# A change to a kernel

A Trainium2 kernel in Tile. Each change is traced through the code before it is run; then its result is given, and at the end why.

## The inputs

From the reference program:

~~~python
D_MODEL = 2048
BATCH = 1
SEQ = 512
DEPTH = 1
DEC_BATCH = 8
DEC_SEQ = 4
PAST_LEN = 4096
PAGE_SIZE = 128
E_CONV = D_MODEL // 2
CONV_W = 3
E_SSM = D_MODEL // 2
GROUP = 16
N_GROUPS = E_SSM // GROUP
P_STATE = 64
N_HEADS = 4
HEAD_DIM = D_MODEL // 8
E_ATTN = N_HEADS * HEAD_DIM
MEM_LEN = 256
N_BRANCH = 3
N_IN = 4 * E_CONV + 2 * E_SSM + 2 * E_ATTN + N_BRANCH * D_MODEL
EPS = 1e-6
kernel_name = "hybrid_conv_s5_memxattn_decode_step"
_drawn_inputs = setup_inputs
def setup_inputs(seed: int = 0) -> dict:
    key = jax.random.key(seed)
    ks = jax.random.split(key, 32)
    f = jnp.float32
    nrm = lambda k, shape, s: jax.random.normal(k, shape, f) * s
    lam_im0 = math.pi * jnp.arange(P_STATE, dtype=f)
    return {
        'x_prompt': nrm(ks[0], (BATCH, SEQ, D_MODEL), 1.0),
        'x_sample': nrm(ks[1], (DEC_BATCH, DEC_SEQ, D_MODEL), 1.0),
        'mem_prompt': nrm(ks[2], (BATCH, MEM_LEN, D_MODEL), 1.0),
        'cache_mem_k': nrm(ks[3], (DEPTH, DEC_BATCH, MEM_LEN, N_HEADS, HEAD_DIM), 1.0),
        'cache_mem_v': nrm(ks[4], (DEPTH, DEC_BATCH, MEM_LEN, N_HEADS, HEAD_DIM), 1.0),
        'state_conv': nrm(ks[5], (DEPTH, DEC_BATCH, CONV_W - 1, E_CONV), 0.5),
        'state_ssm_re': nrm(ks[6], (DEPTH, DEC_BATCH, N_GROUPS, P_STATE), 0.5),
        'state_ssm_im': nrm(ks[7], (DEPTH, DEC_BATCH, N_GROUPS, P_STATE), 0.5),
        'norm_g': 1.0 + nrm(ks[8], (DEPTH, D_MODEL), 0.02),
        'mem_norm_g': 1.0 + nrm(ks[9], (DEPTH, D_MODEL), 0.02),
        'w_in': nrm(ks[10], (DEPTH, D_MODEL, N_IN), D_MODEL ** -0.5),
        'conv_w': nrm(ks[11], (DEPTH, CONV_W, E_CONV), CONV_W ** -0.5),
        'w_conv_out': nrm(ks[12], (DEPTH, E_CONV, D_MODEL), E_CONV ** -0.5),
        'ssm_lambda_re': -0.5 + nrm(ks[13], (DEPTH, N_GROUPS, P_STATE), 0.01),
        'ssm_lambda_im': lam_im0 + nrm(ks[14], (DEPTH, N_GROUPS, P_STATE), 0.01),
        'ssm_log_dt': jax.random.uniform(ks[15], (DEPTH, N_GROUPS), f, math.log(1e-3), math.log(1e-1)),
        'ssm_b_re': nrm(ks[16], (DEPTH, N_GROUPS, P_STATE, GROUP), GROUP ** -0.5),
        'ssm_b_im': nrm(ks[17], (DEPTH, N_GROUPS, P_STATE, GROUP), GROUP ** -0.5),
        'ssm_c_re': nrm(ks[18], (DEPTH, N_GROUPS, GROUP, P_STATE), P_STATE ** -0.5),
        'ssm_c_im': nrm(ks[19], (DEPTH, N_GROUPS, GROUP, P_STATE), P_STATE ** -0.5),
        'ssm_d': 1.0 + nrm(ks[20], (DEPTH, E_SSM), 0.1),
        'w_glu_a': nrm(ks[21], (DEPTH, E_SSM, D_MODEL), E_SSM ** -0.5),
        'w_glu_b': nrm(ks[22], (DEPTH, E_SSM, D_MODEL), E_SSM ** -0.5),
        'w_mem_k': nrm(ks[23], (DEPTH, D_MODEL, E_ATTN), D_MODEL ** -0.5),
        'w_mem_v': nrm(ks[24], (DEPTH, D_MODEL, E_ATTN), D_MODEL ** -0.5),
        'w_attn_out': nrm(ks[25], (DEPTH, E_ATTN, D_MODEL), E_ATTN ** -0.5),
        'w_out': nrm(ks[26], (DEPTH, D_MODEL, D_MODEL), D_MODEL ** -0.5),
        'final_norm_g': 1.0 + nrm(ks[27], (D_MODEL,), 0.02),
    }
def setup_inputs(seed=0):
    import zlib
    import numpy as np
    out = dict(_drawn_inputs(seed))
    spreads = {}
    factors = {'mem_norm_g': 7.656, 'ssm_lambda_re': 16.311, 'ssm_d': 5.037, 'final_norm_g': 7.97}
    for name, (base, spread) in spreads.items():
        noise = np.random.default_rng([zlib.crc32(name.encode()), seed]).standard_normal(out[name].shape)
        drawn = base * np.exp(spread * noise) if base else spread * noise
        out[name] = __import__('jax').numpy.asarray(drawn.astype(out[name].dtype))
    for name, factor in factors.items():
        out[name] = (out[name] * factor).astype(out[name].dtype)
    return out
~~~

## The kernel

This version passes the check below. Parts that the changes do not touch are left out, as marked.

~~~python
from contextlib import ExitStack
import concourse.bass as bass
import concourse.tile as tile
from concourse import mybir
from concourse.masks import make_identity
F32 = mybir.dt.float32
F32R = mybir.dt.float32r
I32 = mybir.dt.int32
AF = mybir.ActivationFunctionType
ALU = mybir.AluOpType
AX = mybir.AxisListType
PSUM = bass.MemoryType.PSUM
DRAM = bass.MemoryType.DRAM
EPS = 1e-6
MAGIC = 12582912.0
D = 2048
E = 1024
T = 544
NH = 272
TP = 512
Q = 8
G = 64
def hybrid_step_kernel(
    tc, x_prompt, x_sample, mem_prompt, cache_mem_k, cache_mem_v, state_conv,
    state_ssm_re, state_ssm_im, norm_g, mem_norm_g, w_in, conv_w, w_conv_out,
    lam_re, lam_im, log_dt, b_re, b_im, c_re, c_im, ssm_d, w_glu_a, w_glu_b,
    w_mem_k, w_mem_v, w_attn_out, w_out, final_norm_g,
    y_prompt, y_sample, new_k, new_v, new_conv_p, new_re_p, new_im_p,
    new_conv_s, new_re_s, new_im_s,
):
    nc = tc.nc
    W_IN = w_in[0]
    V, S, P = nc.vector, nc.scalar, nc.gpsimd
    ctx = ExitStack()
    with ctx:
        const = ctx.enter_context(tc.tile_pool(name="const", bufs=1))
        small = ctx.enter_context(tc.tile_pool(name="small", bufs=6))
# ... lines 38 to 48 stand in the diff
        ys_d = dram.tile([E, T], F32, name="ys_d")
        cv_d = dram.tile([E, T], F32, name="cv_d")
        od_d = dram.tile([E, T], F32, name="od_d")
        gz_d = dram.tile([E, T], F32, name="gz_d")
        gt_d = dram.tile([3, 8, 128, 2, T], F32, name="gt_d")
        kd = dram.tile([16, G, 128], F32, name="kd")
        ident = const.tile([128, 128], F32, name="ident")
        make_identity(nc, ident)
        cw_n = const.tile([56, 128], F32, name="cw_n")
        S.dma_start(out=cw_n[0:24], in_=conv_w[0].rearrange("w (k p) -> (w k) p", p=128))
        S.dma_start(out=cw_n[24:40], in_=norm_g[0].rearrange("(k p) -> k p", p=128))
        S.dma_start(out=cw_n[40:56], in_=mem_norm_g[0].rearrange("(k p) -> k p", p=128))
        cw = const.tile([128, 56], F32, name="cw")
        warm = const.tile([128, 1], F32, name="warm")
        def sqrt_table():
            S.activation(warm, ident[:, 0:1], AF.Sqrt)
        sqrt_table()
        def auxt(name="aux"):
            return aux.tile([128, 512], F32, name=name, tag="aux")
        ct_ps = auxt()
        nc.tensor.transpose(ct_ps[:, :56], cw_n, ident[:56, :56])
        V.tensor_copy(cw, ct_ps[:, :56])
        def split(hi, lo, src):
            S.activation(hi, src, AF.Copy)
# ... lines 73 to 85 stand in the diff
        later = []
        rate = [1]
        def tick(n=None):
            if later:
                later.pop(0)()
            for _ in range(n or rate[0]):
                while bg:
                    try:
                        next(bg[0])
                        break
                    except StopIteration:
                        bg.pop(0)
        def flush():
            while later:
                later.pop(0)()
        def proj(w, col0, rh, rl, nk):
            ps = [ws["mm"].tile([128, 2, 512], F32, name="mmps") for _ in range(2)]
            for blk, hi, lo in stream(w, col0, nk):
                for m in range(2):
                    for q in range(4):
                        kt = blk * 4 + q
                        lh = hi[:, q, m * 128:(m + 1) * 128]
                        ll = lo[:, q, m * 128:(m + 1) * 128]
                        for n in range(2):
                            nc.tensor.matmul(ps[m][:, n, :NH], lh, rh(kt, n),
                                             start=(kt == 0), stop=False)
                        for n in range(2):
                            nc.tensor.matmul(ps[m][:, n, :NH], lh, rl(kt, n),
                                             start=False, stop=False)
                        for n in range(2):
                            nc.tensor.matmul(ps[m][:, n, :NH], ll, rh(kt, n),
                                             start=False, stop=(kt == nk - 1))
                tick()
            return [p[:, :, :NH] for p in ps]
        def two(ap):
            return ap.rearrange("p (n t) -> p n t", n=2)
        def norm_rows(xr, junk, rows, how="act"):
            ss = small.tile([128, 1], F32, name="ss")
            c = {"act": D, "dve": 0, "both": D // 2}[how]
            if c:
                S.activation(junk[:rows, :c], xr[:rows, :c], AF.Square, accum_out=ss[:rows])
            if c < D:
                s2 = small.tile([128, 1], F32, name="ss2") if c else ss
                V.scalar_tensor_tensor(out=junk[:rows, c:], in0=xr[:rows, c:], scalar=1.0,
                                       in1=xr[:rows, c:], op0=ALU.mult, op1=ALU.mult,
                                       accum_out=s2[:rows])
# ... lines 132 to 139 left out
        def rstd_of(ss, rows):
            m = small.tile([128, 1], F32, name="ms")
            V.tensor_scalar(m[:rows], ss[:rows], 1.0 / D, EPS, op0=ALU.mult, op1=ALU.add)
# ... lines 143 to 151 left out
        def transpose_rows(xrs, hi, lo, g0):
            n = len(xrs)
            per = 4 // n
            for kq in range(16 // per):
# ... lines 156 to 161 left out
                for k in range(per):
                    kt = kq * per + k
                    src = pt[:, k * n * 128:(k + 1) * n * 128]
                    g = cw[:, g0 + kt:g0 + kt + 1]
                    S.activation(hi[:, kt, 0:n * 128], src, AF.Copy, scale=g)
                    V.scalar_tensor_tensor(out=lo[:, kt, 0:n * 128], in0=src, scalar=g,
                                           in1=hi[:, kt, 0:n * 128].bitcast(F32),
                                           op0=ALU.mult, op1=ALU.subtract)
        xs = ExitStack()
        xpool = xs.enter_context(tc.tile_pool(name="xpool", bufs=1, side="right", reuse_waits="tile"))
        xh = xpool.tile([128, 16, T], F32R, name="xh")
        xl = xpool.tile([128, 16, T], F32R, name="xl")
# ... lines 174 to 182 left out
        with tc.tile_pool(name="prep", bufs=1, reuse_waits="tile") as prep:
            xrs = [prep.tile([128, D], F32, name=f"xr{i}") for i in range(5)]
            for i in (0, 4, 1, 2, 3):
                load_rows(xrs[i], i)
            for i, how in ((0, "both"), (4, "act"), (1, "both"), (2, "both"), (3, "both")):
                junk = prep.tile([128, D], F32, name="junk", bufs=5)
# ... lines 189 to 196 left out
            split(xh[:, :, TP:T], xl[:, :, TP:T], xd)
            transpose_rows(xrs[:4], xh, xl, 24)
        with tc.tile_pool(name="scp", bufs=1, side="right", reuse_waits="tile") as scp:
# ... lines 200 to 207 left out
        def xrh(kt, n):
            return xh[:, kt, n * NH:(n + 1) * NH]
        def xrl(kt, n):
            return xl[:, kt, n * NH:(n + 1) * NH]
        def s5_work():
            s5s = ExitStack()
            s5t = s5s.enter_context(tc.tile_pool(name="s5t", bufs=1, reuse_waits="tile"))
# ... lines 215 to 217 left out
            with tc.tile_pool(name="par", bufs=1, reuse_waits="tile") as par:
                def pt(name, shape=(G, 64), dt=F32):
                    return par.tile(list(shape), dt, name=name)
# ... lines 221 to 248 left out
                dt_, _ = exp_acc(ld, "dt", (G, 1))
# ... lines 250 to 279 left out
                for _ in range(2):
# ... lines 281 to 285 left out
                PR = pt("PR", (G, 10, 2, 64))
                yield
                PI = pt("PI", (G, 10, 2, 64))
# ... lines 289 to 317 left out
                def cmul(k, i, j):
                    ar, ai = PR[:, 8 - i, 0, :], PI[:, 8 - i, 1, :]
                    br, bi = PR[:, 8 - j, 0, :], PI[:, 8 - j, 1, :]
                    V.tensor_mul(t1, ar, br)
# ... lines 322 to 324 left out
                    V.tensor_mul(t2, ai, br)
# ... lines 326 to 333 left out
                def tab(dst, src, i0, n):
                    pp = auxt()
                    for i in range(n):
                        nc.tensor.transpose(pp[:, i * G:(i + 1) * G],
                                            src[:, i0 + i].rearrange("g r p -> g (r p)"),
# ... lines 339 to 347 left out
            s5 = s5s.enter_context(tc.tile_pool(name="s5", bufs=1, reuse_waits="tile"))
# ... lines 349 to 357 left out
            c0 = cn[0].rearrange("p (q r s) -> p q r s", r=2, s=64)
            c1 = cn[1].rearrange("p (q r s) -> p q r s", r=2, s=64)
            S.dma_start(out=c0[:, :, 0, :], in_=c_re[0].rearrange("g c p -> (g c) p").rearrange("(q r) p -> r q p", r=128))
            S.dma_start(out=c0[:, :, 1, :], in_=c_im[0].rearrange("g c p -> (g c) p").rearrange("(q r) p -> r q p", r=128))
            P.tensor_scalar(c1[:, :, 0, :], c0[:, :, 1, :], -1.0, None, op0=ALU.mult)
            P.tensor_copy(c1[:, :, 1, :], c0[:, :, 0, :])
            P.tensor_copy(c0[:, :, 1, :], c1[:, :, 0, :])
            yield
            for dst, src in ((Cx, cn[0]), (Cs, cn[1])):
                for hf in range(2):
                    pp = auxt()
                    for q in range(4):
                        nc.tensor.transpose(pp[:, q * 128:(q + 1) * 128],
                                            src[:, (hf * 4 + q) * 128:(hf * 4 + q + 1) * 128], ident)
                    V.tensor_copy(dst[:, hf * 512:(hf + 1) * 512], pp)
            bx = slot("bx")
            bs = slot("bs")
            for (o0, src) in ((0, b_re), (64, b_im)):
                S.dma_start(out=v3(bx[o0:o0 + 64]), in_=src[0].rearrange("g p c -> p g c"))
# ... lines 377 to 409 left out
            for q in range(4):
                r = slice(32 * q, 32 * q + 32)
# ... lines 412 to 452 left out
            def load_u(hf):
                gs = slice(32 * hf, 32 * hf + 32)
                for t in range(Q):
                    nc.sync.dma_start(out=U[16 * t:16 * t + 16, gs, 8:72], in_=su_v[:, gs, t * 64:(t + 1) * 64])
                    if t < 4:
                        src = su_v[:, gs, TP + t * 8:TP + t * 8 + 8]
                        nc.sync.dma_start(out=U[16 * t:16 * t + 16, gs, 0:8], in_=src)
                        nc.sync.dma_start(out=U[16 * (t + 4):16 * (t + 4) + 16, gs, 72:80], in_=src)
                    if t % 4 == 3:
                        yield
            for ct in range(8):
# ... lines 464 to 471 left out
                for hf in range(2):
                    pp = auxt()
                    for q in range(4):
                        g = hf * 4 + q
                        nc.tensor.transpose(pp[:, q * 128:(q + 1) * 128],
                                            ab[:, g * 128:(g + 1) * 128], ident)
                    S.copy(bt[:, hf * 512:(hf + 1) * 512], pp)
                for hf in range(2):
                    px = auxt()
                    for q in range(4):
                        g = hf * 4 + q
                        nc.tensor.matmul(px[:, q * 72:(q + 1) * 72], bt[:, g * 128:(g + 1) * 128],
                                         U[:, g0 + g, 8:80], start=True, stop=True)
                    gg = g0 + hf * 4
# ... lines 486 to 525 left out
            for ct in range(8):
# ... lines 527 to 534 left out
                for hf in range(2):
                    py = auxt()
                    for q in range(4):
                        g = hf * 4 + q
# ... lines 539 to 542 left out
                    gg = g0 + hf * 4
                    S.copy(U[:, gg:gg + 4, 0:72], py[:, :288].rearrange("p (g j) -> p g j", j=72))
                if ct % 4 == 3:
                    gs = slice(8 * (ct - 3), 8 * (ct + 1))
# ... lines 547 to 552 left out
            s5s.close()
            yield
        at = {}
        def mem_work():
            ats = ExitStack()
            ap1 = ats.enter_context(tc.tile_pool(name="ap1", bufs=1, reuse_waits="tile"))
            o_all = ap1.tile([128, 8, T], F32, name="o_all")
            qd = ap1.tile([128, 8, 32], F32, name="qd")
            mts = ExitStack()
            mtp = mts.enter_context(tc.tile_pool(name="mtp", bufs=1, reuse_waits="tile"))
# ... lines 563 to 565 left out
            with tc.tile_pool(name="mprep", bufs=1, reuse_waits="tile") as prep:
                mrs = []
                for i in range(2):
                    xr = prep.tile([128, D], F32, name=f"mr{i}")
                    S.dma_start(out=xr, in_=mem_prompt[0, i * 128:(i + 1) * 128, :])
                    junk = prep.tile([128, D], F32, name="mjunk")
                    norm_rows(xr, junk, 128)
                    mrs.append(xr)
                transpose_rows(mrs, mth, mtl, 40)
            at.update(ats=ats, mts=mts, o_all=o_all, qd=qd, mth=mth, mtl=mtl)
        su_done = []
        bg.append(s5_work())
        rate[0] = 2
        with tc.tile_pool(name="sup", bufs=3, side="right", reuse_waits="tile") as sup:
            for p in range(4):
                ps = proj(W_IN, 4 * E + p * 256, xrh, xrl, 16)
                for m in range(2):
                    su_t = sup.tile([128, T], F32, name="su_t")
# ... lines 584 to 586 left out
                if p % 2:
                    su_done.append(p)
        rate[0] = 1
        cvs = ExitStack()
        cvp = cvs.enter_context(tc.tile_pool(name="cvp", bufs=2, side="right", reuse_waits="tile"))
        ncT = cvp.tile([128, 8, 18], F32, name="ncT", bufs=1)
        bg.append(mem_work())
        for p in range(4):
            psc = proj(W_IN, E + p * 256, xrh, xrl, 16)
            ccs = []
            for m in range(2):
                cc = cvp.tile([128, T], F32, name="cc")
                S.copy(two(cc), psc[m])
                ccs.append(cc)
            psh = proj(W_IN, 2 * E + p * 256, xrh, xrl, 16)
            cvo = []
            for m in range(2):
# ... lines 604 to 610 left out
                cv = cvp.tile([128, T], F32, name="cv")
                cvo.append(cv)
                def taps(ct=ct, v=v, vd=vd, cv=cv):
# ... lines 614 to 619 left out
                    for src, sh, o0, n in ((v, 64, 0, TP), (vd, 8, TP, 32)):
                        dst = cv[:, o0:o0 + n]
                        V.tensor_scalar(dst, src[:, 0:n], cw[:, ct:ct + 1], None, op0=ALU.mult)
                        for w in (1, 2):
                            V.scalar_tensor_tensor(out=dst, in0=src[:, w * sh:w * sh + n],
                                                   scalar=cw[:, 8 * w + ct:8 * w + ct + 1], in1=dst,
                                                   op0=ALU.mult, op1=ALU.add)
                later.append(taps)
# ... lines 628 to 632 left out
            for m in range(2):
                ct = 2 * p + m
                sg = cvp.tile([128, T], F32, name="sg")
                S.activation(two(sg), psz[m], AF.Sigmoid)
                V.tensor_mul(two(sg), psz[m], two(sg))
                P.tensor_mul(cvo[m], cvo[m], sg)
                P.dma_start(out=cv_d[ct * 128:(ct + 1) * 128, :], in_=cvo[m])
        ncr = cvp.tile([18, E], F32, name="ncr", tag="row4", bufs=1)
        for hf in range(2):
            pp = auxt()
            for q in range(4):
                nc.tensor.transpose(pp[:18, q * 128:(q + 1) * 128], ncT[:, hf * 4 + q, :], ident)
            V.tensor_copy(ncr[:, hf * 512:(hf + 1) * 512], pp[:18, :])
        P.dma_start(out=new_conv_p[0, 0], in_=ncr[0:2])
        for r in range(2):
            P.dma_start(out=new_conv_s[0, :, r, :], in_=ncr[2 + 8 * r:10 + 8 * r])
        cvs.close()
        tick(1000)
# ... lines 651 to 659 left out
        ap2s = ExitStack()
        ap2 = ap2s.enter_context(tc.tile_pool(name="ap2", bufs=1, reuse_waits="tile"))
        def head_work(hd, qh, ql, kn, vn):
# ... lines 663 to 667 left out
            kh = ap2.tile([128, 2, 256], F32R, name="kh")
            kl = ap2.tile([128, 2, 256], F32R, name="kl")
            split(kh, kl, kT.rearrange("p (a b) -> p a b", a=2))
            vh = ap2.tile([128, 2, 256], F32R, name="vh")
            vl = ap2.tile([128, 2, 256], F32R, name="vl")
            split(vh, vl, vn)
            yield
            p_ts = []
            for lp in range(2):
                sc = auxt()
                for lt in (2 * lp, 2 * lp + 1):
                    scv = sc[:, (lt % 2) * 256:(lt % 2) * 256 + 256]
                    i = 0
                    for dt in range(2):
                        for a, b in ((qh, kh), (qh, kl), (ql, kh)):
# ... lines 683 to 687 left out
                    p_ts.append(p_t)
# ... lines 689 to 691 left out
            for mt in range(2):
# ... lines 693 to 696 left out
                split(ph[:, mt, :], pl[:, mt, :], pT)
# ... lines 698 to 708 left out
        for hd in range(4):
            ps = proj(W_IN, 6 * E + hd * 256, xrh, xrl, 16)
            qh = ap2.tile([128, 2, T], F32R, name="qh")
            ql = ap2.tile([128, 2, T], F32R, name="ql")
            for m in range(2):
                split(two(qh[:, m, :]), two(ql[:, m, :]), ps[m])
                V.tensor_copy(qd[:, hd * 2 + m, :], ps[m][:, 1, 240:272])
            kv = []
            for w, nm, dst in ((w_mem_k[0], "k", new_k), (w_mem_v[0], "v", new_v)):
                ps = ws["mm"].tile([128, 2, 512], F32, name="mmps")
                for blk, hi, lo in stream(w, hd * 256, 16):
                    for mt in range(2):
                        for q in range(4):
                            kt = blk * 4 + q
# ... lines 723 to 725 left out
                            nc.tensor.matmul(o, lh, hi[:, q, :], start=(kt == 0), stop=False)
                            nc.tensor.matmul(o, lh, lo[:, q, :], start=False, stop=False)
                            nc.tensor.matmul(o, ll, hi[:, q, :], start=False, stop=(kt == 15))
                    tick()
# ... lines 730 to 732 left out
                kv.append(nat)
            bg.append(head_work(hd, qh, ql, kv[0], kv[1]))
        def decode_work():
            ap2s.close()
            mts.close()
            with tc.tile_pool(name="ap3", bufs=1, reuse_waits="tile") as ap3:
                kbs, vbs = {}, {}
                def load(d, src, b, name):
                    if b < 8:
                        t = ap3.tile([128, 2, 1024], F32, name=name, bufs=2)
                        P.dma_start(out=t, in_=src[0, b].rearrange("(t p) h d -> p t (h d)", p=128))
# ... lines 744 to 763 left out
                for b in range(8):
# ... lines 765 to 778 left out
                    if prev is not None:
# ... lines 780 to 784 left out
                softmax_rows(sc[:, 0:256], p_t)
                yield
                pp = auxt()
                for mt in range(2):
                    nc.tensor.transpose(pp[:, mt * 128:(mt + 1) * 128], p_t[:, mt * 128:(mt + 1) * 128], ident)
                ppv = pp[:, :256].rearrange("p (t x) -> p t x", t=2)
                for b in range(8):
                    V.tensor_copy(PM[:, b, :, b::8], ppv[:, :, b::8])
                yield
                po = auxt("dpo")
                for b in range(8):
                    vb = vbs.pop(b)
                    for mt in range(2):
                        for hd in range(4):
                            nc.tensor.matmul(po[32 * hd:32 * hd + 32, 0:256], PM[:, b, mt, 32 * hd:32 * hd + 32],
                                             vb[:, mt, hd * 256:(hd + 1) * 256], start=(b == 0 and mt == 0),
                                             stop=(b == 7 and mt == 1))
                    load(vbs, cache_mem_v, b + 2, "vb")
                    if b % 2:
                        yield
                od = ap3.tile([128, 256], F32, name="od")
                V.tensor_copy(od, po[:, 0:256])
                pp = auxt()
                for dt in range(2):
                    nc.tensor.transpose(pp[:, dt * 128:(dt + 1) * 128], od[:, dt * 128:(dt + 1) * 128], ident)
                ov = o_all.rearrange("p (h t) l -> p t h l", t=2)
                V.tensor_copy(ov[:, :, :, TP:T], pp[:, :256].rearrange("p (t h l) -> p t h l", t=2, h=4))
        bg.append(decode_work())
        rate[0] = 2
        with tc.tile_pool(name="azp", bufs=2, side="right", reuse_waits="tile") as azp:
            gzd = azp.tile([128, 8, 32], F32, name="gzd", bufs=1)
            for p in range(4):
                ps = proj(W_IN, 7 * E + p * 256, xrh, xrl, 16)
                for m in range(2):
                    ct = 2 * p + m
                    gz = azp.tile([128, T], F32, name="gz")
                    S.activation(two(gz), ps[m], AF.Sigmoid)
                    V.tensor_mul(two(gz), ps[m], two(gz))
                    P.tensor_copy(gzd[:, ct, :], gz[:, TP:T])
                    P.tensor_mul(o_all[:, ct, 0:TP], o_all[:, ct, 0:TP], gz[:, 0:TP])
            tick(1000)
            V.tensor_mul(o_all[:, :, TP:T], o_all[:, :, TP:T], gzd)
        for ct in range(8):
            S.dma_start(out=od_d[ct * 128:(ct + 1) * 128, :], in_=o_all[:, ct, :])
        ats.close()
# ... lines 830 to 868 stand in the diff
                    P.tensor_mul(st, st, sg)
                    S.activation(sg, st, AF.Square)
                    V.tensor_scalar(sg, sg, 0.044715, 1.0, op0=ALU.mult, op1=ALU.add)
                    P.tensor_mul(sg, sg, st)
                    S.activation(sg, sg, AF.Sigmoid, scale=1.5957691216057308)
                    V.tensor_mul(st, st, sg)
                    S.dma_start(out=gz_d[ct * 128:(ct + 1) * 128, :], in_=st)
# ... lines 876 to 906 stand in the diff
                for k in range(8):
                    for a, t in ((hi, th), (hi, tl), (lo, th)):
                        nc.tensor.matmul(ps, a[:, k, :], t[:, k, :], start=new and i == 0, stop=i == 23,
                                         skip_group_check=not new)
                        i += 1
            s1 = ssm.tile([128, 8, 128], F32, name="sum1")
            pa = psA.tile([128, 512], F32, name="pA")[:, :NH]
            V.tensor_add(s1, a21, a22)
            product(pa, 1, a11, True)
            S.copy(o[0][:, :NH], pa)
            pb = psB.tile([128, 512], F32, name="pB")[:, :NH]
            product(pb, 5, s1, True)
            S.copy(o[1][:, NH:], pb)
            P.tensor_sub(a21, a11, a21)
            V.tensor_sub(a11, s1, a11)
            product(pa, 6, a11, False)
            S.copy(o[0][:, NH:], pa)
            V.tensor_sub(s1, a12, a11)
            product(pb, 3, s1, False)
            V.tensor_add(o[0][:, NH:], pb, o[0][:, NH:])
            product(pa, 7, a21, False)
            V.tensor_add(o[1][:, NH:], pa, o[1][:, NH:])
            pc = psB.tile([128, 512], F32, name="pB")[:, :NH]
            product(pc, 2, a12, True)
# ... lines 931 to 938 stand in the diff
                S.activation(sg[:, 0, :], sg[:, 0, :], AF.Sigmoid)
                S.activation(sg[:, 1, NH:], sg[:, 1, NH:], AF.Sigmoid)
                P.dma_start(out=gt_d[br, jp], in_=sg)
# ... lines 942 to 1004 stand in the diff
                    i = 0
                    for k in range(4):
                        for a, t in ((hi, th), (hi, tl), (lo, th)):
                            nc.tensor.matmul(ps[s], a[:, k, s * 128:(s + 1) * 128], t[:, k, :],
                                             start=new and i == 0, stop=i == 11, skip_group_check=not new)
                            i += 1
            bank = lambda pool, nm: [pool.tile([128, 512], F32, name=nm)[:, :NH] for _ in range(2)]
            t0, t1 = slice(0, NH), slice(NH, T)
            s1 = bp.tile([128, 4, 256], F32, name="bsum")
            pa = bank(pbA, "pbA")
            V.tensor_add(s1, a21, a22)
            product(pa, 1, a11, True)
            for s in range(2):
                S.copy(o[s][:, t0], pa[s])
            pb = bank(pbB, "pbB")
            product(pb, 5, s1, True)
            for s in range(2):
                S.copy(o[2 + s][:, t1], pb[s])
            P.tensor_sub(a21, a11, a21)
            V.tensor_sub(a11, s1, a11)
            product(pa, 6, a11, False)
            for s in range(2):
                S.copy(o[s][:, t1], pa[s])
            V.tensor_sub(s1, a12, a11)
            product(pb, 3, s1, False)
            for s in range(2):
                V.tensor_add(o[s][:, t1], pb[s], o[s][:, t1])
            product(pa, 7, a21, False)
            for s in range(2):
                V.tensor_add(o[2 + s][:, t1], pa[s], o[2 + s][:, t1])
            pc = bank(pbB, "pbB")
            product(pc, 2, a12, True)
            for s in range(2):
                V.tensor_add(o[s][:, t0], pc[s], o[s][:, t0])
            tick()
            product(pa, 4, a22, False)
            for s in range(2):
                S.copy(o[2 + s][:, t0], pa[s])
            tick()
# ... lines 1044 to 1050 stand in the diff
        def outs():
# ... lines 1052 to 1078 stand in the diff
            sg = gate(1, q)
            for m in range(4):
                V.tensor_mul(sg[m], o[m], sg[m])
            o = outs()
            winograd2(w_glu_b[0], q * 512, Fz, o)
            for m in range(4):
                S.activation(o[m], o[m], AF.Sigmoid)
# ... lines 1086 to 1101 stand in the diff
            return ml[kt][:, n * NH:(n + 1) * NH]
        sqrt_table()
        for i in range(5):
            load_rows(yt[i], i)
        fg = fin.tile([128, D], F32, name="fg")
        S.dma_start(out=fg, in_=final_norm_g.partition_broadcast(128))
        ssp = fin.tile([128, 5, 8], F32, name="ssp")
        wlp = ctx.enter_context(tc.tile_pool(name="wlp", bufs=4, reuse_waits="tile"))
        yp_v = y_prompt[0].rearrange("(j t) d -> t j d", t=Q)
        ys_o = y_sample.rearrange("b l d -> l b d")
        def rows_of(i):
            return 128 if i < 4 else 32
        def residual(jp, tiles, oT):
            for i in tiles:
                rows = rows_of(i)
                pp = auxt()
                for m in range(2):
                    nc.tensor.transpose(pp[:rows, m * 128:(m + 1) * 128],
                                        oT[m][:, i * 128:i * 128 + rows], ident)
                yv = yt[i][:rows, jp * 256:(jp + 1) * 256]
                V.tensor_add(yv, pp[:rows, 0:256], yv)
                sq = fin.tile([128, 256], F32, name="sq", bufs=2)
                S.activation(sq[:rows], yv, AF.Square, accum_out=ssp[:rows, i, jp:jp + 1])
                P.tensor_mul(yv, yv, fg[:rows, jp * 256:(jp + 1) * 256])
        def finish(tiles):
            for i in tiles:
                rows = rows_of(i)
                ss = small.tile([128, 1], F32, name="ss")
                V.reduce_sum(out=ss[:rows], in_=ssp[:rows, i, :], axis=AX.X)
                r = rstd_of(ss, rows)
                if i % 2:
                    S.mul(yt[i][:rows], yt[i][:rows], r[:rows, 0:1])
                else:
                    V.tensor_scalar(yt[i][:rows], yt[i][:rows], r[:rows, 0:1], None, op0=ALU.mult)
                if i < 4:
                    for s in range(2):
                        nc.sync.dma_start(out=yp_v[2 * i + s], in_=yt[i][64 * s:64 * s + 64])
                else:
                    for l in range(4):
                        S.dma_start(out=ys_o[l], in_=yt[i][8 * l:8 * l + 8])
        for jp in range(7):
            ps = proj(w_out[0], jp * 256, mrh, mrl, 16)
            oT = [fin.tile([128, T], F32, name="oT", bufs=4) for _ in range(2)]
            for m in range(2):
                S.copy(two(oT[m]), ps[m])
            residual(jp, range(5), oT)
        blocks = list(stream(w_out[0], 7 * 256, 16, wlp))
        ps = [ws["mm"].tile([128, 2, 512], F32, name="mmps") for _ in range(2)]
        oT = [fin.tile([128, T], F32, name="oT", bufs=4) for _ in range(2)]
        for n in range(2):
            for m in range(2):
                for blk, hi, lo in blocks:
                    for q in range(4):
                        kt = blk * 4 + q
                        lh = hi[:, q, m * 128:(m + 1) * 128]
                        ll = lo[:, q, m * 128:(m + 1) * 128]
                        o = ps[m][:, n, :NH]
# ... lines 1159 to 1161 left out
                (S.copy if m else V.tensor_copy)(oT[m][:, n * NH:(n + 1) * NH], ps[m][:, n, :NH])
# ... lines 1163 to 1174 left out
def kernel(**inputs):
# ... lines 1176 to 1182 left out
    for name in _INS:
        a = _np.ascontiguousarray(inputs[name])
        arrays[f"in_{name}_dram"] = a
        args.append(nc.dram_tensor(f"in_{name}_dram", a.shape, _mybir.dt.from_np(a.dtype), kind="ExternalInput").ap())
    for i, (shape, dtype) in enumerate(_OUTS):
        dt = _mybir.dt.from_np(_np.dtype(dtype))
        args.append(nc.dram_tensor(f"out_{i}_dram", shape, dt, kind="ExternalOutput").ap())
# ... lines 1190 to 1192 left out
    return tuple(r.results[0][f"out_{i}_dram"] for i in range(len(_OUTS)))
~~~

## The check

Each version is built for the chip and then run in the instruction-level simulator with its race detector on. The run must end, and the outputs must be finite and agree with the reference within bounds. A version can fail by a data race, a semaphore race, a deadlock, NaN or inf, wrong values, a read of memory that it has not written, or a refusal by the build. The simulator fills memory that was never written with NaN and refuses most reads of bytes that still belong to an earlier tile. Tile gives a tile its slot at its first write; tiles of one tag take their slots in the order in which the code first writes them, while other ready work may be reordered; a deadlock over slots is found when the kernel is built.

## Change 1, to the kernel above

~~~diff
--- before.py
+++ after.py
@@ -38,11 +38,22 @@
         dram = ctx.enter_context(tc.tile_pool(name="dram", bufs=1, space=DRAM))
         aux = ctx.enter_context(tc.tile_pool(name="aux", bufs=4, space=PSUM, side="right"))
         ws = {}
+        wraw = ctx.enter_context(tc.tile_pool(name="wraw", bufs=4, reuse_waits="tile"))
+        whl = ctx.enter_context(tc.tile_pool(name="whl", bufs=2, reuse_waits="tile"))
+        def rings(raw=(), hl=()):
+            ws.update(rawr=[wraw] * 4 + list(raw), hlr=[whl] * 2 + list(hl), nr=0, nh=0)
+        rings()
+        def raw_tile():
+            t = ws["rawr"][ws["nr"] % len(ws["rawr"])].tile([128, 1024], F32, name="raw")
+            ws["nr"] += 1
+            return t
+        def hl_tiles():
+            p = ws["hlr"][ws["nh"] % len(ws["hlr"])]
+            ws["nh"] += 1
+            return p.tile([128, 1024], F32R, name="whi"), p.tile([128, 1024], F32R, name="wlo")
         def open_std():
             st = ws["st"] = ExitStack()
             ctx.callback(st.close)
-            ws["raw"] = st.enter_context(tc.tile_pool(name="wraw", bufs=4, reuse_waits="tile"))
-            ws["hl"] = st.enter_context(tc.tile_pool(name="whl", bufs=2, reuse_waits="tile"))
             ws["mm"] = st.enter_context(tc.tile_pool(name="mm", bufs=2, space=PSUM, reuse_waits="tile"))
         open_std()
         su_d = dram.tile([E, T], F32, name="su_d")
@@ -73,13 +84,16 @@
             V.tensor_sub(lo, src, hi.bitcast(F32))
         def stream(w, col0, nk, pool=None):
             for b in range(nk // 4):
-                raw = ws["raw"].tile([128, 4, 256], F32, name="raw")
+                raw = raw_tile().rearrange("p (k n) -> p k n", k=4)
                 nc.sync.dma_start(
                     out=raw,
                     in_=w[b * 512:(b + 1) * 512, col0:col0 + 256].rearrange(
                         "(k p) n -> p k n", p=128))
-                hi = (pool or ws["hl"]).tile([128, 4, 256], F32R, name="whi")
-                lo = (pool or ws["hl"]).tile([128, 4, 256], F32R, name="wlo")
+                if pool:
+                    hi, lo = (pool.tile([128, 1024], F32R, name=n) for n in ("whi", "wlo"))
+                else:
+                    hi, lo = hl_tiles()
+                hi, lo = (t.rearrange("p (k n) -> p k n", k=4) for t in (hi, lo))
                 split(hi, lo, raw)
                 yield b, hi, lo
         bg = []
@@ -830,39 +844,53 @@
         xts = ExitStack()
         xtp = xts.enter_context(tc.tile_pool(name="xtp", bufs=1, side="right", reuse_waits="tile"))
         XT = {n: (xtp.tile([128, 8, NH], F32R, name=f"xth{n}"), xtp.tile([128, 8, NH], F32R, name=f"xtl{n}"))
-              for n in (4, 5, 6)}
+              for n in (6, 5, 4)}
         blk = lambda kh, n: tuple(x[:, 8 * kh:8 * kh + 8, n * NH:(n + 1) * NH] for x in (xh, xl))
         XT[1], XT[7], XT[2], XT[3] = blk(0, 0), blk(0, 1), blk(1, 0), blk(1, 1)
         szs = ExitStack()
-        szp = szs.enter_context(tc.tile_pool(name="szp", bufs=2, reuse_waits="tile"))
+        szf = szs.enter_context(tc.tile_pool(name="szf", bufs=2, reuse_waits="tile"))
+        szp = szs.enter_context(tc.tile_pool(name="szp", bufs=4, reuse_waits="tile"))
         def factors():
-            for c in range(4):
+            fs = []
+            def adds(c):
                 k2 = slice(2 * c, 2 * c + 2)
                 f = []
-                for n, e in ((1, P), (7, V), (3, P), (2, V)):
-                    t = szp.tile([128, 2, NH], F32, name=f"f{n}", bufs=4 if n == 7 else 2)
-                    e.tensor_add(t, XT[n][0][:, k2].bitcast(F32), XT[n][1][:, k2].bitcast(F32))
+                for n in (1, 7, 3, 2):
+                    t = (szp if n == 7 else szf).tile([128, 2, NH], F32, name=f"f{n}")
+                    P.tensor_add(t, XT[n][0][:, k2].bitcast(F32), XT[n][1][:, k2].bitcast(F32))
                     f.append(t)
-                yield
-                b11, b12, b22, b21 = f
-                V.tensor_sub(b11, b12, b11)
+                fs.append((k2, *f))
+            def subs(c):
+                k2, b11, b12, b22, b21 = fs[c]
+                P.tensor_sub(b11, b12, b11)
                 P.tensor_sub(b12, b22, b12)
-                V.tensor_sub(b22, b22, b11)
+                P.tensor_sub(b22, b22, b11)
                 P.tensor_sub(b21, b21, b22)
-                yield
                 f7.append((b12, k2))
+            def splits(c):
+                k2, b11, b12, b22, b21 = fs[c]
                 for n, t in ((5, b11), (6, b22), (4, b21)):
                     split(XT[n][0][:, k2], XT[n][1][:, k2], t)
+            for c in range(5):
+                if c < 4:
+                    adds(c)
+                    yield
+                if c:
+                    splits(c - 1)
+                    yield
+                if c < 4:
+                    subs(c)
                     yield
         f7 = []
+        rate[0] = 1
         bg.append(factors())
         for p in range(4):
             ps = proj(W_IN, 5 * E + p * 256, xrh, xrl, 16)
             for m in range(2):
                 ct = 2 * p + m
-                st = szp.tile([128, T], F32, name="stage", bufs=4)
+                st = szp.tile([128, T], F32, name="stage")
                 nc.sync.dma_start(out=st, in_=ys_d[ct * 128:(ct + 1) * 128, :])
-                sg = szp.tile([128, T], F32, name="gate", bufs=4)
+                sg = szp.tile([128, T], F32, name="gate")
                 S.activation(two(sg), ps[m], AF.Sigmoid)
                 V.tensor_mul(two(sg), ps[m], two(sg))
                 def gelu(ct=ct, st=st, sg=sg):
@@ -876,31 +904,31 @@
                 later.append(gelu)
         flush()
         tick(1000)
-        for t, k2 in f7:
-            split(XT[7][0][:, k2], XT[7][1][:, k2], t)
+        for i, (t, k2) in enumerate(f7):
+            S.activation(XT[7][0][:, k2], t, AF.Copy)
+            (P if i % 2 else V).tensor_sub(XT[7][1][:, k2], t, XT[7][0][:, k2].bitcast(F32))
         szs.close()
         ws["st"].close()
+        brs = ExitStack()
+        sgp = brs.enter_context(tc.tile_pool(name="sgp", bufs=2, reuse_waits="tile"))
+        bgp = brs.enter_context(tc.tile_pool(name="bgp", bufs=4, reuse_waits="tile"))
         sts = ExitStack()
-        srw = sts.enter_context(tc.tile_pool(name="srw", bufs=3, reuse_waits="tile"))
-        ssm = sts.enter_context(tc.tile_pool(name="ssm", bufs=2, reuse_waits="tile"))
-        shl = sts.enter_context(tc.tile_pool(name="shl", bufs=3, reuse_waits="tile"))
-        sgp = sts.enter_context(tc.tile_pool(name="sgp", bufs=3, reuse_waits="tile"))
+        srw = sts.enter_context(tc.tile_pool(name="srw", bufs=4, reuse_waits="tile"))
+        ssm = sts.enter_context(tc.tile_pool(name="ssm", bufs=1, reuse_waits="tile"))
+        shl = sts.enter_context(tc.tile_pool(name="shl", bufs=1, reuse_waits="tile"))
         psA = sts.enter_context(tc.tile_pool(name="psA", bufs=2, space=PSUM, reuse_waits="tile"))
         psB = sts.enter_context(tc.tile_pool(name="psB", bufs=1, space=PSUM, reuse_waits="tile"))
+        rings([srw] * 4, [shl])
         def winograd(w, col0, XT, o):
-            raw = []
-            for kh in range(2):
-                r = srw.tile([128, 8, 256], F32, name="sraw")
-                for hf in range(2):
-                    r0 = kh * 1024 + hf * 512
-                    nc.sync.dma_start(out=r[:, 4 * hf:4 * hf + 4],
-                                      in_=w[r0:r0 + 512, col0:col0 + 256].rearrange("(k p) n -> p k n", p=128))
-                raw.append(r)
-            a11, a21 = raw[0][:, :, 0:128], raw[0][:, :, 128:256]
-            a12, a22 = raw[1][:, :, 0:128], raw[1][:, :, 128:256]
+            blk = {}
+            for f, kh in ((0, 0), (1, 0), (1, 1), (0, 1)):
+                blk[f, kh] = raw_tile().rearrange("p (k n) -> p k n", k=8)
+                c0 = col0 + 128 * f
+                nc.sync.dma_start(out=blk[f, kh], in_=w[kh * 1024:kh * 1024 + 1024, c0:c0 + 128].rearrange(
+                    "(k p) n -> p k n", p=128))
+            a11, a12, a21, a22 = blk[0, 0], blk[0, 1], blk[1, 0], blk[1, 1]
             def product(ps, n, src, new):
-                hi = shl.tile([128, 8, 128], F32R, name="shi")
-                lo = shl.tile([128, 8, 128], F32R, name="slo")
+                hi, lo = (t.rearrange("p (k n) -> p k n", k=8) for t in hl_tiles())
                 split(hi, lo, src)
                 th, tl = XT[n]
                 i = 0
@@ -931,8 +959,20 @@
             V.tensor_add(o[0][:, :NH], pc, o[0][:, :NH])
             product(pa, 4, a22, False)
             return pa
+        bk = []
+        def load_big(src):
+            for c in range(2):
+                b = []
+                for kh in range(2):
+                    t = bgp.tile([128, 2, T], F32, name="big")
+                    r0 = (4 * kh + 2 * c) * 128
+                    nc.sync.dma_start(out=t, in_=src[r0:r0 + 256, :].rearrange("(k p) t -> p k t", p=128))
+                    b.append(t)
+                bk.append([slice(2 * c, 2 * c + 2), b[0][:, :, :NH], b[0][:, :, NH:], b[1][:, :, :NH], b[1][:, :, NH:]])
         for br in (2, 0, 1):
             for jp in range(8):
+                if (br, jp) == (2, 2):
+                    load_big(od_d)
                 sg = sgp.tile([128, 2, T], F32, name="sgate")
                 pa = winograd(W_IN, 8 * E + br * D + jp * 256, XT, (sg[:, 0, :], sg[:, 1, :]))
                 S.activation(sg[:, 1, :NH], pa, AF.Sigmoid)
@@ -942,63 +982,55 @@
         sts.close()
         xts.close()
         xs.close()
-        brs = ExitStack()
-        fcp = brs.enter_context(tc.tile_pool(name="fcp", bufs=1, side="right", reuse_waits="tile"))
         mgs = ExitStack()
         mgp = mgs.enter_context(tc.tile_pool(name="mgp", bufs=1, reuse_waits="tile"))
         mg = [mgp.tile([128, T], F32, name=f"mg{j}") for j in range(16)]
+        frs = ExitStack()
+        fcp = {}
+        for ns, nb in (((3, 7, 2, 4), 1), ((6,), 2), ((5,), 2), ((1,), 2)):
+            pool = frs.enter_context(tc.tile_pool(name=f"f{ns[0]}p", bufs=nb, side="right", reuse_waits="tile"))
+            fcp.update({n: pool for n in ns})
         bps = ExitStack()
         bp = bps.enter_context(tc.tile_pool(name="bp", bufs=1, reuse_waits="tile"))
+        bxr = bps.enter_context(tc.tile_pool(name="bxr", bufs=1, reuse_waits="tile"))
+        bxh = bps.enter_context(tc.tile_pool(name="bxh", bufs=1, reuse_waits="tile"))
         pbA = bps.enter_context(tc.tile_pool(name="pbA", bufs=2, space=PSUM, reuse_waits="tile"))
         pbB = bps.enter_context(tc.tile_pool(name="pbB", bufs=2, space=PSUM, reuse_waits="tile"))
-        def factor(F, n):
-            F[n] = tuple(fcp.tile([128, 4, NH], F32R, name=f"b{hl}{n}", bufs=2 if n in (1, 5, 6) else 1)
-                         for hl in "hl")
-            return F[n]
-        def factors_of(src, F):
-            bk = []
-            for c in range(2):
-                b = []
-                for kh in range(2):
-                    t = bp.tile([128, 2, T], F32, name="big", bufs=6)
-                    r0 = (4 * kh + 2 * c) * 128
-                    S.dma_start(out=t, in_=src[r0:r0 + 256, :].rearrange("(k p) t -> p k t", p=128))
-                    b.append(t)
-                bk.append((b[0][:, :, :NH], b[0][:, :, NH:], b[1][:, :, :NH], b[1][:, :, NH:]))
+        rings([bxr], [bxh])
+        def build(F, n, c):
+            if n not in F:
+                F[n] = tuple(fcp[n].tile([128, 4, NH], F32R, name=f"b{hl}{n}") for hl in "hl")
+            k2, b11, b12, b21, b22 = bk[c]
+            if n == 5:
+                (P if c else V).tensor_sub(b11, b12, b11)
+            elif n == 6:
+                P.tensor_sub(b12, b12, b22)
+                P.tensor_sub(b11, b22, b11)
+            elif n == 4:
+                P.tensor_sub(b21, b21, b11)
+            src = {1: b11, 5: b11, 6: b11, 3: b22, 7: b12, 2: b21, 4: b21}[n]
+            split(F[n][0][:, k2], F[n][1][:, k2], src)
+            if n == 4 and c:
+                bk.clear()
+        def early(F, src):
+            load_big(src)
             yield
             for n in (1, 5, 6):
-                factor(F, n)
-            rest = []
-            for c, (b11, b12, b21, b22) in enumerate(bk):
-                k2 = slice(2 * c, 2 * c + 2)
-                split(F[1][0][:, k2], F[1][1][:, k2], b11)
-                P.tensor_sub(b11, b12, b11)
-                yield
-                split(F[5][0][:, k2], F[5][1][:, k2], b11)
-                P.tensor_sub(b12, b22, b12)
-                yield
-                P.tensor_sub(b11, b22, b11)
-                split(F[6][0][:, k2], F[6][1][:, k2], b11)
-                yield
-                rest.append((k2, b11, b12, b21, b22))
-            F["rest"] = rest
-        def finish_factors(F):
-            for n, i in ((3, 4), (7, 2), (2, 3), (4, None)):
-                h, l = factor(F, n)
-                for r in F["rest"]:
-                    if i is None:
-                        P.tensor_sub(r[3], r[3], r[1])
-                    split(h[:, r[0]], l[:, r[0]], r[i or 3])
+                for c in range(2):
+                    build(F, n, c)
+                    yield
         def winograd2(w, col0, F, o):
             blk = {}
-            for kh, mh_ in ((0, 1), (1, 1), (0, 0), (1, 0)):
-                t = blk[mh_, kh] = bp.tile([128, 4, 256], F32, name="blk", bufs=5)
+            for kh, mh_ in ((0, 0), (0, 1), (1, 1), (1, 0)):
+                t = blk[mh_, kh] = raw_tile().rearrange("p (k n) -> p k n", k=4)
                 nc.sync.dma_start(out=t, in_=w[kh * 512:kh * 512 + 512, col0 + 256 * mh_:col0 + 256 * mh_ + 256]
                                   .rearrange("(k p) n -> p k n", p=128))
             a11, a12, a21, a22 = blk[0, 0], blk[0, 1], blk[1, 0], blk[1, 1]
             def product(ps, n, src, new):
-                hi = bp.tile([128, 4, 256], F32R, name="bhi", bufs=2)
-                lo = bp.tile([128, 4, 256], F32R, name="blo", bufs=2)
+                if n not in F:
+                    for c in range(2):
+                        build(F, n, c)
+                hi, lo = (t.rearrange("p (k n) -> p k n", k=4) for t in hl_tiles())
                 split(hi, lo, src)
                 th, tl = F[n]
                 for s in range(2):
@@ -1044,7 +1076,7 @@
         def gate(br, q):
             out = []
             for i in range(2):
-                sg = bp.tile([128, 2, T], F32, name="big", bufs=6)
+                sg = sgp.tile([128, 2, T], F32, name="sgate")
                 S.dma_start(out=sg, in_=gt_d[br, 2 * q + i])
                 out += [sg[:, 0, :], sg[:, 1, :]]
             return out
@@ -1052,27 +1084,22 @@
             return [bp.tile([128, T], F32, name="bo", bufs=4) for _ in range(4)]
         rate[0] = 1
         Fa, Fc, Fz = {}, {}, {}
-        for _ in factors_of(od_d, Fa):
-            pass
-        finish_factors(Fa)
-        bg.append(factors_of(cv_d, Fc))
         for q in range(4):
             winograd2(w_attn_out[0], q * 512, Fa, mg[4 * q:4 * q + 4])
+            if not q:
+                bg.append(early(Fc, cv_d))
             sg = gate(2, q)
             for m in range(4):
                 V.tensor_mul(mg[4 * q + m], mg[4 * q + m], sg[m])
-        tick(1000)
-        finish_factors(Fc)
-        bg.append(factors_of(gz_d, Fz))
         for q in range(4):
             o = outs()
             winograd2(w_conv_out[0], q * 512, Fc, o)
+            if not q:
+                bg.append(early(Fz, gz_d))
             sg = gate(0, q)
             for m in range(4):
                 V.tensor_mul(o[m], o[m], sg[m])
                 P.tensor_add(mg[4 * q + m], mg[4 * q + m], o[m])
-        tick(1000)
-        finish_factors(Fz)
         for q in range(4):
             o = outs()
             winograd2(w_glu_a[0], q * 512, Fz, o)
@@ -1086,16 +1113,19 @@
                 V.tensor_mul(sg[m], sg[m], o[m])
                 P.tensor_add(mg[4 * q + m], mg[4 * q + m], sg[m])
         bps.close()
-        brs.close()
+        frs.close()
+        rings()
+        open_std()
+        ytp = ctx.enter_context(tc.tile_pool(name="ytp", bufs=1, side="right", reuse_waits="tile"))
+        yt = [ytp.tile([128, D], F32, name=f"yt{i}") for i in range(5)]
         mhp = ctx.enter_context(tc.tile_pool(name="mhp", bufs=1, side="right", reuse_waits="tile"))
         mh = [mhp.tile([128, T], F32R, name=f"mh{j}") for j in range(16)]
         ml = [mhp.tile([128, T], F32R, name=f"ml{j}") for j in range(16)]
         for j in range(16):
             split(mh[j], ml[j], mg[j])
         mgs.close()
-        open_std()
+        brs.close()
         fin = ctx.enter_context(tc.tile_pool(name="fin", bufs=1, reuse_waits="tile"))
-        yt = [fin.tile([128, D], F32, name=f"yt{i}") for i in range(5)]
         def mrh(kt, n):
             return mh[kt][:, n * NH:(n + 1) * NH]
         def mrl(kt, n):
~~~

### Trace

1. Hunks in order.
- H1: pools `wraw` (4 slots) and `whl` (2) move to kernel scope. `rings()`, `raw_tile()` and `hl_tiles()` rotate tiles over lists of pools.
- H2: `stream` takes its tiles from the rings as views of `[128, 1024]`.
- H3: `factors()` is reordered into adds, subs and splits over `szf`/`szp`.
- H4: the f7 splits alternate V and P. Pools `sgp` (2) and `bgp` (4) go under `brs`; `winograd` loads four 128-column blocks.
- H5: `load_big` fills the list `bk`, and runs at (br, jp) = (2, 2).
- H6: per-factor pools `f3p`, `f6p`, `f5p`, `f1p` on the right; `build(F, n, c)` replaces `factor`/`finish_factors`; `early` is the background generator.
- H7: `gate` uses `sgp`. The branch loops lose `tick(1000)` and `finish_factors`.
- H8: the end reopens `mm`, puts `ytp` on the right, and closes `brs` later.

2. H1/H2, ring slots. `rings()` gives four raw entries of one pool with four slots, so counter values 0..3 take its slots and 4 reuses the first. For hl, each call takes one whi and one wlo slot out of two. `split` reads raw before any later request, and `wlp` with `pool` set holds four blocks in four slots. In the Winograd phase there are 8 raw entries against 4 blocks a call. In the branch phase there are 5 raw entries against 4 blocks. No call needs more slots than exist, so no cycle arises here.

3. H3, slot lifetime in `szf` (2 slots per name). Trip c=0: adds(0), subs(0). c=1: adds(1), splits(0), subs(1). c=2: adds(2) needs the slot of f1 from c=0, whose last readers were issued in splits(0). c=4: splits(3) only. f7 tiles last to the end, and `szp` has four slots for four. The in-place chain is T1 = b12-b11, T3 = b22-b12, T2 = b22-T1, b21-T2; the order of the lines keeps each input alive. `tick(1000)` still drains this generator before f7 is read.

4. H4, f7. XT[7] aliases `xh`/`xl` block (0, 1). The adds read XT[7], XT[1], XT[2], XT[3] earlier, and all projections from `xrh` are issued before `flush()`. P subtracts SBUF operands only, which is legal for it. XT[7] is written by `S.activation` before the subtraction reads it. Closed.

5. H4, blocks in `winograd`. `blk[f, kh]` holds rows kh*1024.. and columns 128f... The old a11 and a21 were halves of raw[0] and a12, a22 of raw[1]. New a11 = blk[0,0], a12 = blk[0,1], a21 = blk[1,0], a22 = blk[1,1]: the same assignment.

6. Space in the gate phase, per partition: wraw 16384, whl 16384, sgp 2*4352 = 8704, bgp 4*4352 = 17408, srw 16384, ssm 4096, shl 8192, xpool 2*34816 = 69632, xtp 6*8704 = 52224. Sum 209408 against about 212,800. ident, cw_n and cw add 960, warm and `small` a little; part of those pools is left out, so the exact total is unknown. Branch phase: 32768 + 26112 + mg 34816 + bsum 4096 + bo 8704 + bxr 4096 + bxh 8192 + factors 87040 = 205824. Both appear to fit.

7. H6, the algebra. For n == 6: `P.tensor_sub(b12, b12, b22)` leaves b12-b22, and n == 7 splits that b12. The removed line was `P.tensor_sub(b12, b22, b12)`, giving b22-b12. Does the weight side flip too? `winograd2` still has `P.tensor_sub(a21, a11, a21)`, and product 7 accumulates with plus. So product 7 is (a11-a21)(b12-b22), the negative of the required term. It feeds `o[2 + s][:, t1]` and, through pa, `o[2 + s][:, t0]`. Half of every branch output is finite but wrong, already for Fa.

8. H6, Fa itself. `product` builds both c for a missing n, in the order 1, 5, 6, 3, 7, 2, 4. F1 is split from b11 before n == 5 overwrites it; n == 4 uses b11 = T2, and `bk.clear()` runs after the last. Every byte of F[n] is written before the matmuls read it. So the first call is complete, apart from the sign.

9. H6/H7, how far does `early(Fc, cv_d)` get? It is appended after `winograd2` for q=0. Its first `next` does `load_big` and yields. Then come builds (1,0), (1,1), (5,0), (5,1), (6,0), (6,1), each followed by a yield. Seven resumptions are needed.
`rate[0] = 1`, so each `tick()` gives one resumption. `winograd2` holds exactly two, one after product 2 and one after product 4. `gate`, `outs` and the branch loops have none, and `tick(1000)` is removed. Nothing else is in `bg`, since the earlier generators were drained.
- q=1: load, (1,0).
- q=2: (1,1), (5,0).
- q=3: (5,1), (6,0).
That is six. Build (6,1) has not run.

10. What then happens in `winograd2(w_conv_out[0], 0, Fc, o)`? Product 1: 1 is in F, both halves written. Product 5: likewise. Product 6: `if n not in F` is false, because build(Fc, 6, 0) entered F[6]. So nothing is built, and `th, tl = F[n]` is used with `for k in range(4)`. k = 0, 1 were written through k2 = slice(0, 2). k = 2, 3 were written by nobody. The missing (6,1) runs only at the first tick of this call, after product 2, which is later in program order; Tile's dependency tracking then makes that write follow the read.

11. What lies in those bytes? `f6p` has two slots per name; Fa took the first and Fc the second. On the right side f3p takes 34816 bytes and f6p the next 17408, an area that `xpool` (69632 bytes, the first of that side's long-lived pools) used before. Thus the bytes hold xh/xl data of a released tile, or under another placement were never written. Either way the matmul reads half a tile that its own tile never received.
Product 7 then also builds c=1 from a b12 that has not been subtracted, a further error.

12. H8. The left stack closes bps, mgs, brs, in reverse order of opening; the right closes frs before ytp and mhp. `yt` is written by `load_rows` before `residual` reads it. Peak there is 32768 + 26112 + 34816 + 40960 + 69632 = 204464. No new suspicion.

13. Weighing. Two faults are certain on every schedule: the flipped sign of factor 7, which shows only when outputs are compared, and the read of the unwritten half of F[6] in the first conv call, which the simulator refuses when that matmul executes. The second is met first during the run. The forecast is a read of memory not written by its tile, with wrong values behind it.

Verdict before the run: it reads memory that it has not written, or goes out of bounds (chance of passing: 3 in 100).

### Result

The version read memory that it had not written, or went out of bounds.

~~~text
RuntimeError: Attempt to read data for sbuf tensor bh6_17583 (id: 1487) accessed memory that's potentially conflicting with
  - xh_100 (line 186, 
~~~

## Trying a fix

Steps 9 to 11 found it: bh6_17583 is the half-built high part of Fc[6], and xh_100 (line 186) the old tile beneath it. The seventh resumption is missing, so the yield after load_big(src) goes. Step 7's reversed factor 7 is mended too.

~~~diff
--- before.py
+++ after.py
@@ -1005,5 +1005,5 @@
                 (P if c else V).tensor_sub(b11, b12, b11)
             elif n == 6:
-                P.tensor_sub(b12, b12, b22)
+                P.tensor_sub(b12, b22, b12)
                 P.tensor_sub(b11, b22, b11)
             elif n == 4:
@@ -1015,5 +1015,4 @@
         def early(F, src):
             load_big(src)
-            yield
             for n in (1, 5, 6):
                 for c in range(2):
~~~

Three calls give six ticks, and early now needs exactly six resumptions to finish (6, 1), for Fc and again for Fz. The seventh only ends the generator, before the next one is appended. The subtraction again matches a11-a21, so product 7 has its right sign. The count has no margin, though it is fixed by the code. Left are faults that the early stop hid in the last phase. Chance of passing: 88 in 100.

The patched version passed the check.

The patched version passed: six ticks now cover the six builds, for `Fc` and, by the same count, for `Fz`. It was not run on a chip. The patch cures the fault and gives up only the resumption that held `load_big` alone. Its margin is nil, and `if n not in F` still takes a half-built factor for a whole one; `tick(1000)` before each consuming loop would mend that. Neither hunk was tested alone.

## Why change 1 failed

An entry in `F` is taken for a complete factor, though `build` enters it with its first half, so a background build must finish before the first call that uses it. In the kernel before the change, `tick(1000)` and `finish_factors` before the conv and glu loops ensured this. On a chip (not run) the matmul, issued before that half is written, would multiply stale bytes. For the second fault: product 7 takes a11-a21, so its factor must be b22-b12.

The trace in hindsight. The forecast was right, and by the real cause. Steps 9 and 10 decided it.

False, neither affecting the finding: step 6, "ident, cw_n and cw add 960": 512 + 512 + 224 = 1248. Step 12, "= 204464": the printed terms sum to 204288.

Step 11 left open whether the bytes were old `xh`/`xl` data or never written; the message names `xh`. Its placement of `f6p` was partly a guess about the allocator. Step 6's total rested on left-out parts. The first run stopped before any outputs were compared, so it does not show the sign fault of step 7. The patched version restores that operand order and its outputs agree with the reference, which supports step 7, though the order was not tested alone.

To carry over. When a drain of a background generator is removed, count its yields against the ticks before the first consumer. Check too whether a membership test such as `if n not in F` can succeed on a factor only half built.
